# A change to a kernel

A Trainium2 kernel in raw Bass. Each change is traced through the code before it is run; then its result is given, and at the end why.

## The inputs

From the reference program:

~~~python
D_MODEL = 1024
BATCH = 1
SEQ = 256
DEPTH = 1
GRID_W = 64
CTX_LEN = 256
HEAD_DIM = 64
A_HEADS = 8
A_KV_HEADS = 2
A_GROUP = A_HEADS // A_KV_HEADS
A_WIDTH = A_HEADS * HEAD_DIM
B_HEADS = 4
B_V_DIM = 2 * HEAD_DIM
B_WIDTH = B_HEADS * B_V_DIM
N_BRANCH = 2
A_Q_COLS = A_HEADS * HEAD_DIM
A_KV_COLS = A_KV_HEADS * HEAD_DIM
B_QK_COLS = B_HEADS * 2 * HEAD_DIM
IN_SPLIT = [A_Q_COLS, A_KV_COLS, A_KV_COLS, B_QK_COLS, B_QK_COLS, B_WIDTH, D_MODEL, D_MODEL]
IN_COLS = sum(IN_SPLIT)
IN_OFFSETS = [int(v) for v in np.cumsum(IN_SPLIT)[:-1]]
ROPE_THETA = 10000.0
AXIS_PAIRS = HEAD_DIM // 4
Q_BLOCK = 128
N_EXPERTS = 32
TOP_K = 4
D_EXPERT = D_MODEL
SWIGLU_LIMIT = 7.0
SWIGLU_ALPHA = 1.702
MOE_BLOCK = 128
N_MOD = 6
EPS = 1e-6
SUBLN_EPS = 1e-5
N_HEADS_SB = 8
N_HEADS_FOX = 8
N_HEADS_MOBA = 8
BRANCH_WIDTH = 8 * HEAD_DIM
N_BRANCH_2 = 3
D_FF = 4 * D_MODEL
MOBA_BLOCK = 256
MOBA_TOPK = 3
MOBA_Q_CHUNK = 32
RMS_EPS = 1e-6
NEG_INF = -1e30
FORGET_BIAS_INIT = 2.0
def setup_inputs(seed=0):
    out = dict(first_inputs(seed))
    for name, value in second_inputs(seed + 1).items():
        if name != "x":
            out[name + "_2"] = value
    return out
def setup_inputs(seed=0):
    import zlib
    import numpy as np
    out = dict(_drawn_inputs(seed))
    spreads = {}
    factors = {'norm_attn': 4.557,
     'q_norm_a': 8.0,
     'k_norm_a': 8.0,
     'q_norm_b': 6.902,
     'k_norm_b': 7.443,
     'lambda_q1': 4.374,
     'lambda_q2': 181.104,
     'lambda_k2': 4.676,
     'subln_b': 3.871,
     'router_b': 3.994,
     'b_gate': 8.0,
     'b_up': 8.0,
     'b_down': 8.0,
     'norm_mix_2': 4.473,
     'norm_mlp_2': 9.299,
     'norm_final_2': 19.997}
    for name, (base, spread) in spreads.items():
        noise = np.random.default_rng([zlib.crc32(name.encode()), seed]).standard_normal(out[name].shape)
        drawn = base * np.exp(spread * noise) if base else spread * noise
        out[name] = __import__('jax').numpy.asarray(drawn.astype(out[name].dtype))
    for name, factor in factors.items():
        out[name] = (out[name] * factor).astype(out[name].dtype)
    return out
~~~

## The kernel

This version passes the check below. Parts that the changes do not touch are left out, as marked.

~~~python
import math
from contextlib import ExitStack
import numpy as np
import concourse.bass as bass
from concourse import mybir
F32 = mybir.dt.float32
I32 = mybir.dt.int32
ALU = mybir.AluOpType
ACT = mybir.ActivationFunctionType
AX = mybir.AxisListType
P = 128
T = 256
TT = T // P
CTX = 256
D = 1024
KC = D // P
HD = 64
# ... lines 18 to 20 left out
N_EXP, TOP_K = 32, 4
# ... lines 22 to 27 left out
RING = 6
RING2 = 4
CAP = 64
EG = 4
GROUPS = N_EXP // EG
BLK_EXP = 6
# ... lines 34 to 36 left out
W_GATE, W_OA, W_OB, W_OUT, W_MOE = 17, 21, 22, 23, 25
W_QKV2 = W_MOE + N_EXP * BLK_EXP
# ... lines 39 to 41 left out
W_UP2 = W_OUT2 + 2
W_DOWN2 = W_UP2 + 8
W_END = W_DOWN2 + 8
C_ID, C_SUF, C_STRICT, C_ULE, C_ONES, C_ADDT, C_ZERO, C_CMASK, C_NREL = (
# ... lines 46 to 69 left out
    both = np.repeat(cos, 2, axis=1)
# ... lines 71 to 77 left out
def two_blocks(nc, t, out):
    ctx = ExitStack()
    with ctx:
# ... lines 81 to 83 left out
        def sem(name):
            if name not in sems:
                sems[name] = ctx.enter_context(nc.semaphore(name))
            return sems[name]
# ... lines 88 to 93 left out
        g_moe = sb("g_moe", D)
# ... lines 95 to 100 left out
        ps_t = ctx.enter_context(nc.psum_tensor("ps", [P, 8 * 512], F32))
        def area(at, words):
            assert at + words <= ARENA
            return arena[:, at:at + words]
        def bank(b, n=512):
            return ps_t[:, 512 * b:512 * b + n]
# ... lines 107 to 114 left out
        ident = cst(C_ID)
# ... lines 116 to 202 left out
        hT2 = area(0, 2048).rearrange("p (j q) -> p j q", j=KC)
        Q2 = area(2048, 3072).rearrange("p (b c q) -> p b c q", b=3, c=4)
        K2 = area(8192, 3072).rearrange("p (b c k) -> p b c k", b=3, c=4)
        V2 = area(11264, 3072).rearrange("p (b t c) -> p b t c", b=3, t=TT)
        OT = area(14336, 3072).rearrange("p (b c q) -> p b c q", b=3, c=4)
# ... lines 208 to 210 left out
        P2 = area(18176, 768).rearrange("p (b w) -> p b w", b=2)
        PT2 = area(18944, 1536).rearrange("p (b w) -> p b w", b=4)
# ... lines 213 to 219 stand in the diff
        hid = area(6656, 8192).rearrange("p (j q) -> p j q", j=32)
        upc = [area(a, 1024).rearrange("p (t n) -> p t n", t=TT) for a in (19968, 14848)]
        upu, upv = area(20992, 256), area(21248, 256)
        up_a = [spare(n // 2)[:, 3072 + 512 * (n % 2):3584 + 512 * (n % 2)].rearrange("p (j q) -> p j q", j=4)
# ... lines 224 to 229 stand in the diff
            table, rest, last = {}, 0, {}
            for i in range(8):
                for n in UP_ORDER[i]:
# ... lines 233 to 235 left out
                    last[b] = 7 * i + UP_READ[i].index(n) + 1
            return table, last
        UP_BANK, UP_LAST = up_banks()
# ... lines 239 to 244 left out
        P_BANK = (None, 4, 5, 7, 6, 0, 1, 2)
        P_ORDER = (1, 2, 5, 6, 7, 4, 3)
        P_LAST = (1, 6, 5, 7, 2, 3, 4)
        def kind2(s):
            return ((2, 0, 1) if s < 6 else (0, 1, 2))[(s // 2) % 3]
# ... lines 250 to 256 stand in the diff
        loaded = [sem(f"block_loaded{s}") for s in range(RING)]
# ... lines 258 to 260 left out
        X["used"], X["before"] = block_used, W_MOE
        MRING = 8
# ... lines 263 to 274 left out
        def moe_loaded(k):
            s = MRING - 1 if k == ASIDE else moe_place(k) % MRING
            r = moe_ring(s)
            return sem(f"extra_loaded{s - 4}") if r is None else loaded[r]
# ... lines 279 to 283 left out
        loaded2 = [sem(f"block2_loaded{s}") for s in range(RING2)]
        used2 = sem("block2_used")
        block = ctx.enter_context(nc.Block())
        GROUP_BLOCKS = EG * BLK_EXP
        def weight_block(q, m, last=False):
# ... lines 289 to 293 left out
        def used_count(X, u, q, m, last=False):
            return u * GROUP_BLOCKS + (X["before"] + weight_block(q, m, last) + 2)
        def wq_view(i, cols=512):
            return slot(i)[:, 0:KC * cols].rearrange("p (j n) -> p j n", j=KC)
# ... lines 298 to 304 left out
        def ov_passes(e, n, body, before=None):
# ... lines 306 to 315 left out
        def _(sp_):
            passes = [None]
            def load(i, dst, src):
                j = i - W_QKV2
                if j >= RING2:
                    sp_.wait_ge(used2, j - RING2 + 1)
# ... lines 322 to 325 left out
                sp_.dma_start(dst, src).then_inc(loaded2[j % RING2] if j >= 0 else loaded[i % RING], 16)
# ... lines 327 to 350 left out
            def block_load(X, g, q, m, half, k):
                src = t[("w_gate", "w_up", "w_down")[m]][bass.ds(g * EG + q, 1), half * 512:half * 512 + 512, :]
                sp_.dma_start(moe_block(k).rearrange("p c n -> p (c n)"),
                              src.rearrange("e (p c) n -> p (e c n)", c=4)).then_inc(moe_loaded(k), 16)
            def expert_load(X, u, g, q, m, last=False):
                k = weight_block(q, m, last)
                for half in range(2):
                    sp_.wait_ge(X["used"], u * GROUP_BLOCKS + (X["before"] - MRING + k + half + 1))
# ... lines 359 to 364 left out
            def first_loads(X, u, first):
                for k in (0, 1, 2):
                    free = W_MOE - RING + k + 1 if first else u * GROUP_BLOCKS + (X["before"] - MRING + k + 2)
                    sp_.wait_ge(X["used"], free)
                    block_load(X, 0, 0, k // 2, k % 2, k)
                for k, (q, m) in ((4, (1, 0)), (6, (1, 1)), (8, (0, 2)), (10, (2, 0))):
                    for half in range(2):
# ... lines 372 to 374 left out
                        if n == 4 and first:
                            sp_.wait_ge(X["used"], W_MOE - RING + 4)
                        elif n in (7, 8) and first:
                            sp_.wait_ge(X["used"], W_MOE - RING + n - 2)
                        elif n > 8 and first:
                            sp_.wait_ge(X["used"], X["before"] - MRING + n)
                        elif not first:
                            sp_.wait_ge(X["used"], u * GROUP_BLOCKS + (X["before"] - MRING + n + 1))
# ... lines 383 to 436 left out
        def _(act):
# ... lines 438 to 444 left out
            act.activation(sigc, vec[:, V_C:V_C + 16], ACT.Sigmoid).then_inc(sem("sigc_done"), 1)
            def turned(i):
                act.wait_ge(sem("ht_tr"), 2 * i + 1)
                act.activation(hT[:, 0:4, P * i:P * i + P], bank(4 + 2 * (i % 2)).rearrange("p (j q) -> p j q", j=4),
                               ACT.Copy).then_inc(sem("ht_act"), 1)
            for i in range(4):
                act.wait_ge(sem(f"x_in{i}"), 16)
                src = xres[:, i, :] if i < 2 else ctx_in[:, i - 2, :]
# ... lines 453 to 495 left out
            for s in range(16):
# ... lines 497 to 509 left out
                else:
                    act.activation(VB[:, s - 12, :], b, ACT.Copy).then_inc(sem("proj_read"), 1)
# ... lines 512 to 524 left out
            def pt_out(k):
                act.wait_ge(sem("pt_done"), k + 1)
                b = bank(4 + k % 2)
                if k < 16:
# ... lines 529 to 531 left out
                    dst = pta(2 * (c % 2) + g)[:, :, P * qt:P * qt + P]
                    b = b.rearrange("p (k q) -> p k q", k=4)
                else:
                    act.wait_ge(sem("pv_done"), max(3, k - 16 + 1))
                    dst = ptb((k - 16) % 4)
                    b = b.rearrange("p (a b q) -> p a b q", a=2, b=2)
                act.activation(dst, b, ACT.Copy).then_inc(sem("pt_read"), 1)
            def pv_out(v):
                act.wait_ge(sem("pv_done"), v + 1)
                if v < 4:
                    act.activation(yaT[:, v, :], bank(6, T), ACT.Copy).then_inc(sem("pv_read"), 1)
                else:
                    act.activation(obuf[:, v - 4, :], bank(6, P), ACT.Copy).then_inc(sem("pv_read"), 1)
# ... lines 545 to 548 left out
            for k in range(24 + 1):
# ... lines 550 to 555 left out
                if gate_fill(k) is not None and gate_fill(k) % 2 == 1:
                    s = gate_fill(k) // 2
                    act.wait_ge(sem("gate_done"), s + 1)
                    act.activation(sig[:, s, :], bank(7), ACT.Copy).then_inc(sem("gate_read"), 1)
# ... lines 560 to 570 left out
            for s in range(8):
                act.activation(sig[:, s, :], sig[:, s, :], ACT.Sigmoid).then_inc(sem("sig_ready"), 1)
            for half in range(2):
                act.wait_ge(sem("ybt_done"), half + 1)
# ... lines 575 to 580 left out
            def norm_sum(dst, i, done, per):
                act.wait_ge(sem(done), per * (i + 1))
                act.activation(dst[:, i, :], xres[:, i, :], ACT.Square, accum_out=ss[:, i:i + 1]).then_inc(sem("ss_done"), 1)
# ... lines 584 to 613 left out
            def sigmoid_out(X, it, q):
                act.wait_ge(X["gate_min"], it * EG + (q + 1))
                act.activation(sbuf_, gbuf, ACT.Sigmoid, scale=ALPHA).then_inc(X["sig_done"], 1)
            def act_out(X, it, q):
                act.wait_ge(X["tr_done"], it * 5 + (q + 1 if q < 2 else q + 2))
                act.activation(actT, bank(3).rearrange("p (c f s) -> p c f s", c=4, f=2),
                               ACT.Copy).then_inc(X["tr_read"], 1)
            def group_act(X, it, u, last):
# ... lines 622 to 626 left out
                act.activation(WST, bank(3), ACT.Copy).then_inc(X["tr_read"], 1)
# ... lines 628 to 634 left out
            def pass_act(X, it0, u0, first):
                gather_out(X, it0)
                if first:
                    act.wait_ge(sem("bd_done"), 1)
                    act.activation(wtT[0:N_EXP, :], bank(3)[0:N_EXP, 0:T], ACT.Copy).then_inc(sem("bd_read"), 1)
# ... lines 640 to 650 left out
            def norm_out(i, tag, vcol):
                act.wait_ge(sem(tag + "_tr"), 2 * i + 1)
                for j in range(4):
                    last = act.activation(hT2[:, j, P * i:P * i + P], bank(4 + 2 * i)[:, P * j:P * j + P], ACT.Copy,
# ... lines 655 to 659 left out
                norm_out(i, "hx", V_NX2)
            def projected2(s):
# ... lines 662 to 675 stand in the diff
                    last = act.activation(K2[:, br, 2 * half:2 * half + 2, :],
                                          b.rearrange("p (c q) -> p c q", c=2), ACT.Copy)
                else:
                    last = act.activation(V2[:, br, half, :], b, ACT.Copy)
                last.then_inc(sem("proj2_read"), 1)
            for s in range(STICK_STEPS):
                projected2(s)
# ... lines 683 to 687 left out
            def stick_out(p):
                act.wait_ge(sem("pv2_done"), p + 1)
                act.activation(OT[:, 0, p, :], bank(6 + p % 2, T), ACT.Copy).then_inc(sem("ot_read"), 1)
            for p in range(4):
                act.wait_ge(sem("z_done"), p + 1)
# ... lines 693 to 696 left out
                act.activation(zs[:, 512:768].rearrange("p (h q) -> p h q", h=2), z[:, :, T:T + P],
                               ACT.Copy).then_inc(sem("z_read"), 1)
# ... lines 699 to 707 left out
                if p:
                    act.wait_ge(sem("pv2_done"), p)
# ... lines 710 to 712 left out
            def exps2(u):
                act.wait_ge(sem("mx2_done"), u + 1)
                for qt in range(2):
                    c0, n = (0, P) if qt == 0 else (P, T)
                    last = act.activation(P2[:, u % 2, c0:c0 + n], P2[:, u % 2, c0:c0 + n], ACT.Exp,
                                          bias=nmax[:, 2 * (u % 4) + qt:2 * (u % 4) + qt + 1],
                                          accum_out=lsum[:, 2 * (u % 4) + qt:2 * (u % 4) + qt + 1])
                last.then_inc(sem("ex2_done"), 1)
            def pt2_out(u):
                act.wait_ge(sem("pt2_done"), u + 1)
# ... lines 723 to 754 stand in the diff
                norm_sum(xn3, i, "x4_done", 2)
        @block.vector
        def _(dve):
            roots = [0]
            def mean_square(dst, sums, n, eps):
                dve.tensor_scalar(dst, sums, 1.0 / n, eps, ALU.mult, ALU.add).then_inc(sem("mean_ready"), 1)
# ... lines 761 to 777 left out
            for i in range(4):
# ... lines 779 to 782 left out
                src = xres[:, i, :] if i < 2 else ctx_in[:, i - 2, :]
                dve.tensor_scalar(xn4[:, i, :], src, rstd[:, i:i + 1], None, ALU.mult).then_inc(sem("xn_done"), 1)
# ... lines 785 to 819 left out
            for u in range(12):
# ... lines 821 to 831 left out
                src = raw[:, u % 2, 0:n].rearrange("p (h d) -> p h d", d=HD)
# ... lines 833 to 883 left out
            def normalise(k):
# ... lines 885 to 890 left out
                else:
# ... lines 892 to 898 left out
                    dve.scalar_tensor_tensor(prob[:, n % 4, :], prob[:, n % 4, :], linv[:, n:n + 1],
                                             prob[:, (n + 1) % 4, :], ALU.mult, ALU.subtract).then_inc(sem("pn_done"), 1)
# ... lines 901 to 926 left out
            def norm_tile(dst, i, sums, name):
                dve.wait_ge(sem("ss_done"), sums + i + 1)
                inverse_rms(rstd[:, i:i + 1], ss[:, i:i + 1], D, EPS)
                dve.drain()
                dve.tensor_scalar(dst[:, i, :], xres[:, i, :], rstd[:, i:i + 1], None, ALU.mult).then_inc(sem(name), 1)
# ... lines 932 to 1020 left out
            def gate_dve(X, u, q):
                dve.wait_ge(X["used"], used_count(X, u, q, 0))
# ... lines 1023 to 1026 left out
            def up_dve(X, it, u, q):
                dve.wait_ge(X["sig_done"], it * EG + (q + 1))
                dve.tensor_tensor(tbuf, gbuf, sbuf_, ALU.mult)
                dve.wait_ge(X["used"], used_count(X, u, q, 1))
# ... lines 1031 to 1039 left out
            def y_out(X, u, q, last=False):
                dve.wait_ge(X["used"], used_count(X, u, q, 2, last))
# ... lines 1042 to 1134 left out
            dve.scalar_tensor_tensor(fsm[:, 64:80], fsm[:, 0:16], 0.0, fsm[:, 48:64], ALU.min, ALU.subtract)
# ... lines 1136 to 1140 left out
            strict = cst(C_STRICT).unsqueeze(1).broadcast_to([P, 2, P])
            addt = cst(C_ADDT).unsqueeze(1).broadcast_to([P, 2, P])
# ... lines 1143 to 1148 stand in the diff
                    dve.wait_ge(sem("w_done"), p)
                dve.scalar_tensor_tensor(te, zs, -1.0, zs, ALU.mult, ALU.min).then_inc(sem("t_done"), 1)
# ... lines 1151 to 1159 left out
                dve.tensor_tensor(te, zs, ps_t[:, 2048:2048 + 768], ALU.subtract).then_inc(sem("s_read"), 1)
                dve.drain()
# ... lines 1162 to 1167 stand in the diff
                if u < 8:
                    dve.wait_ge(sem("cb_done"), u + 1)
# ... lines 1170 to 1180 left out
                dve.wait_ge(sem("sc2_done"), u + 1)
# ... lines 1182 to 1191 left out
                dve.tensor_scalar(nmax[:, m0:m0 + 2], linv[:, 16 + m0:18 + m0], -1.0, None,
                                  ALU.mult).then_inc(sem("mx2_done"), 1)
            def normalise2(u):
                m0 = 2 * (u % 4)
                dve.wait_ge(sem("ex2_done"), u + 1)
                dve.reciprocal(linv[:, m0:m0 + 2], lsum[:, m0:m0 + 2])
                dve.drain()
                for qt in range(2):
                    c0, n = (0, P) if qt == 0 else (P, T)
# ... lines 1201 to 1211 stand in the diff
                    dve.wait_ge(sem("g2_read"), 4 * n + s + 1)
                    dve.wait_ge(sem("l2_done"), 4 * n + s + 1)
                    if n == 0:
                        dve.tensor_tensor(m, bank(4 + s), sig2(n, s), ALU.mult).then_inc(sem("l2_read"), 1)
                    else:
                        dve.tensor_tensor(mt2, bank(4 + s), sig2(n, s), ALU.mult).then_inc(sem("l2_read"), 1)
                        dve.drain()
                        dve.tensor_tensor(m, m, mt2, ALU.add)
# ... lines 1220 to 1258 stand in the diff
                           hid[:, 4 * i:4 * i + 2, P:T], hid[:, 4 * i + 2:4 * i + 4, P:T],
                           [quarter_sums(i)[0][:, n] for n in range(4)]).then_inc(sem("tokens_ready"), 1)
            for step in up_sums(0):
                pass
            def x3_add(tt, hh):
                dve.wait_ge(sem("wo2_done"), 2 * tt + hh + 1)
                xx = xres[:, tt, 512 * hh:512 * hh + 512]
                dve.tensor_tensor(xx, bank(2 * tt + hh), xx, ALU.add).then_inc(sem("x3_done"), 1)
# ... lines 1267 to 1271 left out
            x3_add(1, 1)
# ... lines 1273 to 1290 stand in the diff
                elif n == 5:
                    last = dve.tensor_tensor(upv, p, upu, ALU.add)
                elif n == 7:
                    dve.tensor_tensor(c22, p, upv, ALU.add)
                    last = dve.tensor_tensor(upu, p, upu, ALU.add)
                elif n == 3:
# ... lines 1297 to 1299 left out
                last.then_inc(sem("up2_read"), 1)
# ... lines 1301 to 1306 left out
            for i in range(8):
                sums = up_sums(i + 1) if i < 7 else down_sums(0)
# ... lines 1309 to 1314 left out
            for i in range(1, 8):
                if i >= 2:
                    dve.wait_ge(used2, W_DOWN2 - W_QKV2 + i - 1)
# ... lines 1318 to 1346 left out
            dve.tensor_tensor(x21, x21, p4, ALU.subtract).then_inc(sem("x4_done"), 2)
# ... lines 1348 to 1355 left out
        def _(pe):
            def ready(i):
                j = i - W_QKV2
                if j >= 0:
                    pe.wait_ge(loaded2[j % RING2], 16 * (j // RING2 + 1))
                else:
                    pe.wait_ge(loaded[i % RING], 16 * (i // RING + 1))
            owed = [False]
            used_now = [block_used]
            def used():
                owed[0] = True
            def tell_used(first):
                if owed[0]:
                    first.then_inc(used_now[0], 1)
                owed[0] = False
# ... lines 1371 to 1399 left out
            def mod_transpose(n):
# ... lines 1401 to 1403 left out
                src = (modp2 if n else modp)[:, n % 2, :]
# ... lines 1405 to 1450 left out
            for s in range(16):
# ... lines 1452 to 1455 left out
                dst = bank(s % 4)
# ... lines 1457 to 1651 left out
            def halves(X, u, q, m, dst, stationary, last=False, between=None):
                for half in range(2):
# ... lines 1654 to 1663 left out
                    mm.then_inc(X["used"], 1)
# ... lines 1665 to 1779 left out
            def by_feature(dst, w, c0, src, chunks):
                for c in range(2):
                    last = product(dst[:, T * c:T * c + T],
                                   [(w[:, j, c0 + P * c:c0 + P * c + P], src[:, j, :]) for j in range(chunks)])
                return last
# ... lines 1785 to 1793 stand in the diff
                    pe.wait_ge(sem("hx_dve"), s + 1)
# ... lines 1795 to 1801 stand in the diff
                if half:
                    used()
                last.then_inc(sem("proj2_done"), 1)
            for s in range(STICK_STEPS):
                project2(s)
# ... lines 1807 to 1823 left out
            def stick_scores(p):
# ... lines 1825 to 1829 left out
                last.then_inc(sem("z_done"), 1)
            pe.wait_ge(sem("proj2_read"), STICK_STEPS)
            stick_scores(0)
            suffix = cst(C_SUF)
            for p in range(4):
# ... lines 1835 to 1848 left out
                if p >= 2:
                    pe.wait_ge(sem("ot_read"), p - 1)
# ... lines 1851 to 1858 left out
                last.then_inc(sem("pv2_done"), 1)
            def scores2(u):
                br, c = 1 + u // 8, u % 8 // 2
                if u < 8:
# ... lines 1863 to 1871 left out
                    last.then_inc(sem("cb_done"), 2)
                if u:
                    pe.wait_ge(sem("mx2_done"), u)
                if c == 0:
                    pe.wait_ge(sem("proj2_read"), 6 * br + 4)
                for r, c0, c1, key, q in head_pair(Q2[:, br, c, :], K2[:, br, c, :]):
# ... lines 1878 to 1880 left out
                        last = pe.matmul(bank(2 + r)[:, P:P + T], q[:, P:T], key, start=True, stop=True)
# ... lines 1882 to 1905 stand in the diff
                for d0, s0 in ((0, 0), (P, P), (2 * P, 2 * P)):
                    last = pe.transpose(bank(4)[:, d0:d0 + P], P2[:, u % 2, s0:s0 + P], ident)
# ... lines 1908 to 1916 stand in the diff
                ready(W_BR2 + n)
# ... lines 1918 to 1923 stand in the diff
                    last.then_inc(sem("l2_done"), 1)
            pe.wait_ge(sem("g2_read"), 12)
# ... lines 1926 to 1931 left out
            def up_product(i, n):
                j0, tile, source = {1: (0, 0, None), 2: (4, 0, None), 3: (4, 1, up_a[3]), 4: (4, 1, None),
                                    5: (0, 1, up_a[0]), 6: (0, 0, up_a[1]), 7: (0, 0, up_a[2])}[n]
                w, (t2, t3, t4) = wq_view(W_UP2 + i), up_b(i)
                b = {1: w[:, 0:4, 0:T], 2: w[:, 4:8, 0:T], 3: w[:, 4:8, T:2 * T], 4: t4, 5: w[:, 0:4, T:2 * T],
                     6: t2, 7: t3}[n]
# ... lines 1938 to 1944 stand in the diff
                if i >= 2:
                    pe.wait_ge(sem("hid_done"), 2 * (i - 1))
                for half in range(2):
                    for c in range(2):
                        for tt in range(TT):
                            f = 2 * half + c
                            last = pe.transpose(bank(4 + 2 * (i % 2) + half)[:, T * c + P * tt:T * c + P * tt + P],
                                                upc[i % 2][:, tt, P * f:P * f + P], ident)
                    last.then_inc(sem("up2_turned"), 1)
            for i in range(8):
                ready(W_UP2 + i)
                for m, n in enumerate(UP_ORDER[i]):
                    if i == 0:
# ... lines 1958 to 1960 left out
                        if n == 4:
                            norm_transpose(xn3, 1, "hy")
                            pe.wait_ge(sem("hy_act"), 2)
# ... lines 1964 to 1972 stand in the diff
                used()
            for i in range(8):
                ready(W_DOWN2 + i)
                pe.wait_ge(sem("hid_done"), 2 * i + 2)
                w = w4_view(W_DOWN2 + i)
                sa, (t2, t3, t4) = quarter_sums(i)
                def hidden(c, tt):
                    return hid[:, 4 * i + c, P * tt:P * tt + P]
                terms = {
# ... lines 1982 to 1984 left out
                    4: lambda c: (hidden(2 + c, 1), t4[:, c]),
                    5: lambda c: (sa[:, 0, c], w[:, c, 512:1024]),
                    6: lambda c: (sa[:, 1, c], t2[:, c]),
                    7: lambda c: (sa[:, 2, c], t3[:, c]),
# ... lines 1989 to 1998 stand in the diff
                        a, b = terms[n](c)
                        last = pe.matmul(bank(P_BANK[n]), a, b, start=i == 0 and c == 0, stop=i == 7 and c == 1)
                        tell_used(last)
# ... lines 2002 to 2040 left out
~~~

## The check

Each version is built for the chip and then run in the instruction-level simulator with its race detector on. The run must end, and the outputs must be finite and agree with the reference within bounds. A version can fail by a data race, a semaphore race, a deadlock, NaN or inf, wrong values, a read of memory that it has not written, or a refusal by the build. The simulator fills memory that was never written with NaN and refuses most reads of bytes that still belong to an earlier tile. The race detector takes semaphore waits and drains, with what follows from them, as order. Queue order serves between TensorE's matmuls and transposes, except in the row-tile case below; on another engine it does not order a compute instruction's write after an earlier compute instruction's read, whatever the distance. It also counts as data races, when nothing orders them, two engines on one PSUM bank and 32-partition quadrant, reads included; two matmuls from different row tiles of one tiling mode into one bank and quadrant; and two Pool instructions in which different Q7 cores both read or both write the same 16 partitions, the cores being counted from each operand's start partition. A wait on an engine's compute instruction covers its earlier compute instructions. Most reads of SBUF or PSUM bytes last written under another tensor's name are refused, padding included.

## Change 1, to the kernel above

~~~diff
--- before.py
+++ after.py
@@ -213,7 +213,7 @@
         fsm = area(21248, 128)
         ckeys = area(7936, 256)
         def sig2(n, q):
-            k = 4 * (n % 2) + q
+            k = 4 * n + q
             return area(5120 + 512 * k if k < 6 else 2048 + 512 * (k - 6), 512)
         mixT = area(8192, 2048).rearrange("p (j q) -> p j q", j=KC)
         mt2 = area(11264, 512)
@@ -224,6 +224,16 @@
                 for n in range(4)]
         def up_b(i):
             return [spare(i % 2)[:, 1024 * n:1024 * n + 1024].rearrange("p (j c) -> p j c", j=4) for n in range(3)]
+        UNITS = 8
+        UNIT_A, UNIT_B = (1, 2, 6, 7), (5, 3, 4)
+        TURNED = (0, 2, 3, 4, 5, 6, 7)
+        W_UNIT = W_QKV2 + 7
+        unit_c = [area(a, 1024).rearrange("p (t n) -> p t n", t=TT) for a in (11264, 8192)]
+        unit_p1, unit_u, unit_v = (g_moe[:, T * n:T * n + T] for n in range(3))
+        def unit_done(u, n):
+            return 7 * u + (UNIT_A + UNIT_B).index(n) + 1
+        def unit_out(u):
+            return V2[:, 2] if u == 1 else unit_c[TURNED.index(u) % 2]
         UP_ORDER = [(1, 2, 4, 6, 5, 7, 3)] + 7 * [(1, 2, 6, 5, 7, 3, 4)]
         UP_READ = [(1, 2, 6, 5, 7, 4, 3)] + 7 * [(1, 2, 6, 5, 7, 3, 4)]
         def up_banks():
@@ -250,7 +260,7 @@
         STICK_STEPS = 6
         TURN_STEP = 14
         def step_bank(s):
-            return s % 4 if s < STICK_STEPS else s % 2 if s < 28 else s - 26
+            return s % 4 if s < STICK_STEPS else s % 2
         def filler_step(u):
             return TURN_STEP + u - u // 8 if u < 16 and u % 8 < 7 else None
         block_used = sem("block_used")
@@ -662,14 +672,7 @@
                 br, kind, half = s // 6, kind2(s), s % 2
                 act.wait_ge(sem("proj2_done"), s + 1)
                 b = bank(step_bank(s))
-                if s >= 18:
-                    n, q = (s - 18) // 4, (s - 18) % 4
-                    if (n, q) == (1, 1):
-                        act.wait_ge(sem("cb_done"), 8)
-                    if (n, q) == (1, 2):
-                        act.wait_ge(sem("z_done"), 4)
-                    last = act.activation(sig2(n, q), b, ACT.Copy)
-                elif kind == 0:
+                if kind == 0:
                     last = act.activation(Q2[:, br, 2 * half:2 * half + 2, :],
                                           b.rearrange("p (c q) -> p c q", c=2), ACT.Copy, scale=HD ** -0.5)
                 elif kind == 1:
@@ -723,32 +726,80 @@
                 if u >= 4:
                     act.wait_ge(sem("pv2_done"), 4 + (u - 4) // 2 + 1)
                 act.activation(PT2[:, u % 4, :], bank(4, 384), ACT.Copy).then_inc(sem("pt2_read"), 1)
-            for u in range(16 + 2):
-                if u < 16:
-                    exps2(u)
-                if 0 <= u - 1 < 16:
+            def ot_out(v):
+                act.wait_ge(sem("pv2_done"), 4 + v + 1)
+                act.activation(OT[:, 1 + v // 4, v % 4, :], bank(6, T), ACT.Copy).then_inc(sem("ot_read"), 1)
+            def unit_copy(u, n):
+                act.wait_ge(sem("up2_done"), unit_done(u, n))
+                dst = {1: unit_p1, 6: unit_u, 5: unit_v, 3: unit_out(u)[:, 0, T:2 * T]}[n]
+                act.activation(dst, bank(0, T), ACT.Copy).then_inc(sem("unit_copied"), 1)
+            def unit_turned(t, half):
+                act.wait_ge(sem("up2_turned"), 2 * t + half + 1)
+                src = bank(7 if t < 6 else 2 + half)
+                if t == 0:
+                    last = act.activation(K2[:, 2, 2 * half:2 * half + 2, :], src.rearrange("p (c q) -> p c q", c=2),
+                                          ACT.Copy)
+                else:
+                    n, q = (t - 1) // 2, 2 * ((t - 1) % 2) + half
+                    if (n, q) == (1, 1):
+                        act.wait_ge(sem("cb_done"), 8)
+                    if (n, q) == (1, 2):
+                        act.wait_ge(sem("z_done"), 4)
+                    if (n, q) == (2, 0):
+                        act.wait_ge(sem("sc2_done"), 16)
+                    last = act.activation(sig2(n, q), src, ACT.Copy)
+                last.then_inc(sem("proj2_read"), 1)
+            def sigmoid2(n, q):
+                act.activation(sig2(n, q), sig2(n, q), ACT.Sigmoid).then_inc(sem("g2_read"), 1)
+            exps2(0)
+            for u in range(16):
+                s = filler_step(u)
+                if u:
                     pt2_out(u - 1)
-                if filler_step(u) and filler_step(u) < 26:
-                    projected2(filler_step(u))
-                if u >= 2 and u % 2 == 1:
-                    v = (u - 3) // 2
-                    act.wait_ge(sem("pv2_done"), 4 + v + 1)
-                    act.activation(OT[:, 1 + v // 4, v % 4, :], bank(6 + v % 2, T),
-                                   ACT.Copy).then_inc(sem("ot_read"), 1)
+                if u >= 3 and u % 2 == 1:
+                    ot_out((u - 3) // 2)
+                k = (s - TURN_STEP) // 2 if s else None
+                if s and s % 2 == 0:
+                    unit_copy(k, 1)
+                elif s:
+                    unit_copy(k, 5)
+                    if k - 1 in TURNED:
+                        unit_turned(TURNED.index(k - 1), 0)
+                if u + 1 < 16:
+                    exps2(u + 1)
+                if s and s % 2 == 0:
+                    unit_copy(k, 6)
+                elif s:
+                    unit_copy(k, 3)
+                    if k - 1 in TURNED:
+                        unit_turned(TURNED.index(k - 1), 1)
+            pt2_out(15)
+            unit_copy(7, 1)
+            for q in range(2):
+                sigmoid2(0, q)
+            unit_copy(7, 6)
+            sigmoid2(0, 2)
+            ot_out(7)
+            unit_copy(7, 5)
+            unit_turned(5, 0)
+            unit_copy(7, 3)
+            unit_turned(5, 1)
+            sigmoid2(0, 3)
+            for q in range(2):
+                sigmoid2(1, q)
+            for half in range(2):
+                unit_turned(6, half)
             act.drain()
-            for n in range(2):
-                for q in range(4):
-                    act.activation(sig2(n, q), sig2(n, q), ACT.Sigmoid).then_inc(sem("g2_read"), 1)
+            for q in range(2):
+                sigmoid2(1, 2 + q)
             for q in range(4):
-                act.wait_ge(sem("proj2_done"), 26 + q + 1)
-                act.wait_ge(sem("l2_read"), q + 1)
-                act.activation(sig2(2, q), bank(q), ACT.Sigmoid).then_inc(sem("g2_read"), 1)
+                sigmoid2(2, q)
             norm_sum(xn3, 0, "x3_done", 2)
             norm_out(0, "hy", V_NM2)
             norm_sum(xn3, 1, "x3_done", 2)
             norm_out(1, "hy", V_NM2)
             for s in range(16):
-                act.wait_ge(sem("up2_turned"), s + 1)
+                act.wait_ge(sem("up2_turned"), 2 * len(TURNED) + s + 1)
                 act.activation(hid[:, 2 * s:2 * s + 2, :].rearrange("p j q -> p (j q)"), bank(4 + s % 4),
                                ACT.Copy).then_inc(sem("hid_done"), 1)
             for i in range(TT):
@@ -1143,6 +1194,40 @@
             def diagonals(a):
                 return (a[:, 0:512].rearrange("p (h q) -> p h q", h=2)[:, :, 0:P],
                         a[:, 512:768].rearrange("p (h q) -> p h q", h=2))
+            def weight_sums(i, quarters, out, minus=False):
+                (b11, b12, b21, b22), (t2, t3, t4) = quarters, out
+                j = i - W_QKV2
+                dve.wait_ge(loaded2[j % RING2], 16 * (j // RING2 + 1))
+                dve.tensor_tensor(t3, b22, b12, ALU.subtract)
+                dve.drain()
+                yield
+                dve.tensor_tensor(b12, b12, b11, ALU.subtract)
+                dve.drain()
+                yield
+                dve.tensor_tensor(t2, b22, b12, ALU.subtract)
+                dve.drain()
+                yield
+                dve.tensor_tensor(t4, *((b21, t2) if minus else (t2, b21)), ALU.subtract).then_inc(sem("sums_ready"), 1)
+                yield
+            def token_sums(a11, a12, a21, a22, out):
+                s1, s2, s3, s4 = out
+                dve.drain()
+                dve.tensor_tensor(s1, a21, a22, ALU.add)
+                dve.drain()
+                dve.tensor_tensor(s2, s1, a11, ALU.subtract)
+                dve.drain()
+                dve.tensor_tensor(s3, a11, a21, ALU.subtract)
+                last = dve.tensor_tensor(s4, a12, s2, ALU.subtract)
+                return last
+            def feature_quarters(i):
+                w = wq_view(i)
+                return w[:, 0:4, 0:T], w[:, 0:4, T:2 * T], w[:, 4:8, 0:T], w[:, 4:8, T:2 * T]
+            def feature_sums():
+                token_sums(hT2[:, 0:4, 0:P], hT2[:, 4:8, 0:P], hT2[:, 0:4, P:T], hT2[:, 4:8, P:T],
+                           up_a).then_inc(sem("tokens_ready"), 1)
+            def unit_sums(u):
+                return weight_sums(W_UNIT + u, feature_quarters(W_UNIT + u), up_b(u), True) if u < UNITS else iter(())
+            first_unit = unit_sums(0)
             for p in range(4):
                 dve.wait_ge(sem("z_read"), p + 1)
                 if p:
@@ -1162,6 +1247,12 @@
                 for d in diagonals(te):
                     last = dve.tensor_tensor(d, d, addt, ALU.add)
                 last.then_inc(sem("d_done"), 1)
+                if p == 0:
+                    dve.wait_ge(sem("hx_act"), 2)
+                    feature_sums()
+                if p >= 2:
+                    next(first_unit)
+                    next(first_unit)
             zmask = const[:, C_ZERO:C_ZERO + T]
             def scores2(u):
                 cm = CM[:, u % 2]
@@ -1201,11 +1292,35 @@
                     last = dve.tensor_scalar(P2[:, u % 2, c0:c0 + n], P2[:, u % 2, c0:c0 + n],
                                              linv[:, m0 + qt:m0 + qt + 1], None, ALU.mult)
                 last.then_inc(sem("pn2_done"), 1)
+            def unit_part(u, n):
+                dve.wait_ge(sem("up2_done"), unit_done(u, n))
+                dve.wait_ge(sem("unit_copied"), 4 * u + (1 if n == 2 else 3))
+                c = unit_out(u)
+                dst, add = {2: (c[:, 0, 0:T], unit_p1), 7: (c[:, 1, T:2 * T], unit_v), 4: (c[:, 1, 0:T], unit_u)}[n]
+                dve.tensor_tensor(dst, bank(1, T), add, ALU.add).then_inc(sem("up2_read"), 1)
             scores2(0)
+            sums = None
             for u in range(16):
+                s = filler_step(u)
                 if u + 1 < 16:
                     scores2(u + 1)
-                normalise2(u)
+                k = (s - TURN_STEP) // 2 if s else None
+                if s and s % 2 == 0:
+                    sums = unit_sums(k + 1)
+                    normalise2(u)
+                    unit_part(k, 2)
+                elif s:
+                    unit_part(k, 7)
+                    normalise2(u)
+                else:
+                    normalise2(u)
+                if s:
+                    next(sums, None)
+                    next(sums, None)
+                if s and s % 2:
+                    unit_part(k, 4)
+            for n in (2, 7, 4):
+                unit_part(7, n)
             for n in range(3):
                 for s in range(4):
                     m = mixT[:, 2 * s:2 * s + 2, :].rearrange("p j q -> p (j q)")
@@ -1220,39 +1335,12 @@
                         dve.drain()
             dve.drain()
             dve.sem_inc(sem("mix_done"), 1)
-            def weight_sums(i, quarters, out):
-                (b11, b12, b21, b22), (t2, t3, t4) = quarters, out
-                j = i - W_QKV2
-                dve.wait_ge(loaded2[j % RING2], 16 * (j // RING2 + 1))
-                dve.tensor_tensor(t3, b22, b12, ALU.subtract)
-                dve.drain()
-                yield
-                dve.tensor_tensor(b12, b12, b11, ALU.subtract)
-                dve.drain()
-                yield
-                dve.tensor_tensor(t2, b22, b12, ALU.subtract)
-                dve.drain()
-                yield
-                dve.tensor_tensor(t4, t2, b21, ALU.subtract).then_inc(sem("sums_ready"), 1)
-                yield
             def up_sums(i):
-                w = wq_view(W_UP2 + i)
-                return weight_sums(W_UP2 + i, (w[:, 0:4, 0:T], w[:, 0:4, T:2 * T], w[:, 4:8, 0:T], w[:, 4:8, T:2 * T]),
-                                   up_b(i))
+                return weight_sums(W_UP2 + i, feature_quarters(W_UP2 + i), up_b(i))
             def down_sums(i):
                 w = w4_view(W_DOWN2 + i)
                 return weight_sums(W_DOWN2 + i, (w[:, 0:2, 0:512], w[:, 0:2, 512:1024], w[:, 2:4, 0:512],
                                                  w[:, 2:4, 512:1024]), quarter_sums(i)[1])
-            def token_sums(a11, a12, a21, a22, out):
-                s1, s2, s3, s4 = out
-                dve.drain()
-                dve.tensor_tensor(s1, a21, a22, ALU.add)
-                dve.drain()
-                dve.tensor_tensor(s2, s1, a11, ALU.subtract)
-                dve.drain()
-                dve.tensor_tensor(s3, a11, a21, ALU.subtract)
-                last = dve.tensor_tensor(s4, a12, s2, ALU.subtract)
-                return last
             def mlp_sums(i):
                 dve.wait_ge(sem("hid_done"), 2 * i + 2)
                 token_sums(hid[:, 4 * i:4 * i + 2, 0:P], hid[:, 4 * i + 2:4 * i + 4, 0:P],
@@ -1273,18 +1361,17 @@
             norm_tile(xn3, 1, 8, "hy_xn")
             norm_out(1, "hy", V_NM2)
             dve.wait_ge(sem("hy_act"), 2)
-            token_sums(hT2[:, 0:4, 0:P], hT2[:, 4:8, 0:P], hT2[:, 0:4, P:T], hT2[:, 4:8, P:T],
-                       up_a).then_inc(sem("tokens_ready"), 1)
+            feature_sums()
             def up_part(i, n):
                 c = upc[i % 2]
                 c11, c12, c21, c22 = c[:, 0, 0:T], c[:, 0, T:2 * T], c[:, 1, 0:T], c[:, 1, T:2 * T]
                 p = bank(UP_BANK[i, n][0], T)
-                dve.wait_ge(sem("up2_done"), 7 * i + UP_ORDER[i].index(n) + 1)
+                dve.wait_ge(sem("up2_done"), 7 * UNITS + 7 * i + UP_ORDER[i].index(n) + 1)
                 if n == 1:
                     last = dve.tensor_copy(upu, p)
                 elif n == 2:
                     if i >= 2:
-                        dve.wait_ge(sem("up2_turned"), 2 * (i - 1))
+                        dve.wait_ge(sem("up2_turned"), 2 * len(TURNED) + 2 * (i - 1))
                     last = dve.tensor_tensor(c11, p, upu, ALU.add)
                 elif n == 6:
                     last = dve.tensor_tensor(upu, p, upu, ALU.add)
@@ -1785,9 +1872,7 @@
             def project2(s):
                 kind, half = kind2(s), s % 2
                 i = W_QKV2 + s // 2
-                if s >= 28:
-                    pe.wait_ge(sem("mx2_done"), 16)
-                elif s >= 4:
+                if s >= 4:
                     pe.wait_ge(sem("proj2_read"), s - 3 if s < STICK_STEPS else s - 1)
                 if s < 2:
                     pe.wait_ge(sem("hx_act"), s + 1)
@@ -1795,7 +1880,7 @@
                 ready(i)
                 w = wq_view(i)
                 b = bank(step_bank(s))
-                if kind < 2 or s >= 18:
+                if kind < 2:
                     last = by_feature(b, w, T * half, hT2, KC)
                 else:
                     last = product(b, [(hT2[:, j, P * half:P * half + P], w[:, j, :]) for j in range(KC)])
@@ -1882,24 +1967,90 @@
                 last.then_inc(sem("sc2_done"), 2)
             def weighted2(v):
                 pe.wait_ge(sem("pt2_read"), 2 * v + 2)
-                pe.wait_ge(sem("ot_read"), 4 + v - 1)
+                pe.wait_ge(sem("ot_read"), 4 + v)
                 br = 1 + v // 4
-                if v % 4 == 0:
+                if v == 0:
                     pe.wait_ge(sem("proj2_read"), 6 * br + 6)
+                if v == 4:
+                    pe.wait_ge(sem("up2_read"), 6)
+                    pe.wait_ge(sem("unit_copied"), 8)
                 for kc in range(2):
                     for hh in range(2):
                         h = 2 * (v % 4) + hh
                         pt = PT2[:, (2 * v + hh) % 4, :]
-                        dst = bank(6 + v % 2, T)[64 * hh:64 * hh + 64, :]
+                        dst = bank(6, T)[64 * hh:64 * hh + 64, :]
                         last = pe.matmul(dst if kc == 0 else dst[:, P:T], V2[:, br, kc, HD * h:HD * h + HD],
                                          pt[:, 0:T] if kc == 0 else pt[:, T:T + P], start=kc == 0, stop=kc == 1)
                 last.then_inc(sem("pv2_done"), 1)
+            def unit_product(u, n):
+                j0, tile, source = {1: (0, 0, None), 2: (4, 0, None), 3: (4, 1, up_a[3]), 4: (4, 1, None),
+                                    5: (0, 1, up_a[0]), 6: (0, 0, up_a[1]), 7: (0, 0, up_a[2])}[n]
+                w, (t2, t3, t4) = wq_view(W_UNIT + u), up_b(u)
+                b = {1: w[:, 0:4, 0:T], 2: w[:, 4:8, 0:T], 3: w[:, 4:8, T:2 * T], 4: t4, 5: w[:, 0:4, T:2 * T],
+                     6: t2, 7: t3}[n]
+                a = hT2[:, j0:j0 + 4, P * tile:P * tile + P] if source is None else source
+                if n == 1:
+                    ready(W_UNIT + u)
+                if n in (1, 2):
+                    if u == 0:
+                        pe.wait_ge(sem("proj2_read"), TURN_STEP + n - 2)
+                    elif n == 1:
+                        pe.wait_ge(sem("unit_copied"), 4 * u)
+                    else:
+                        pe.wait_ge(sem("up2_read"), 3 * u)
+                elif n in (6, 5, 3):
+                    pe.wait_ge(sem("unit_copied"), 4 * u + {6: 1, 5: 2, 3: 3}[n])
+                    if n == 6:
+                        pe.wait_ge(sem("sums_ready"), u + 1)
+                        pe.wait_ge(sem("tokens_ready"), 1)
+                else:
+                    pe.wait_ge(sem("up2_read"), 3 * u + {7: 1, 4: 2}[n])
+                dst = bank(0 if n in (1, 6, 5, 3) else 1, T)
+                for j in range(4):
+                    last = pe.matmul(dst, a[:, j, :], b[:, j, :], start=n in (1, 2, 7) and j == 0,
+                                     stop=j == 3, skip_group_check=n not in (1, 2, 7))
+                    if j == 0:
+                        tell_used(last)
+                last.then_inc(sem("up2_done"), 1)
+                if n == 4:
+                    used()
+            def unit_turn(t, half):
+                u = TURNED[t]
+                pe.wait_ge(sem("up2_read"), 3 * u + 3)
+                pe.wait_ge(sem("unit_copied"), 4 * u + 4)
+                if t == 6:
+                    pe.wait_ge(sem("mx2_done"), 16)
+                elif (t, half) == (0, 0):
+                    pe.wait_ge(sem("ot_read"), 4)
+                else:
+                    pe.wait_ge(sem("proj2_read"), TURN_STEP + 2 * t + half)
+                b = bank(7 if t < 6 else 2 + half)
+                for c in range(2):
+                    for tt in range(TT):
+                        f = 2 * half + c
+                        last = pe.transpose(b[:, T * c + P * tt:T * c + P * tt + P],
+                                            unit_out(u)[:, tt, P * f:P * f + P], ident)
+                last.then_inc(sem("up2_turned"), 1)
+            def unit_half(s):
+                u = (s - TURN_STEP) // 2
+                if s % 2 == 0:
+                    for n in UNIT_A:
+                        unit_product(u, n)
+                    return
+                t = TURNED.index(u - 1) if u - 1 in TURNED else None
+                unit_product(u, 5)
+                if t is not None:
+                    unit_turn(t, 0)
+                unit_product(u, 3)
+                if t is not None:
+                    unit_turn(t, 1)
+                unit_product(u, 4)
             scores2(0)
             for u in range(16):
                 if u % 2 and u + 1 < 16:
                     scores2(u + 1)
                 if filler_step(u):
-                    project2(filler_step(u))
+                    unit_half(filler_step(u))
                 pe.wait_ge(sem("pn2_done"), u + 1)
                 if u:
                     pe.wait_ge(sem("pt2_read"), u)
@@ -1908,9 +2059,9 @@
                 last.then_inc(sem("pt2_done"), 1)
                 if u >= 2 and u % 2 == 0:
                     weighted2(u // 2 - 1)
-            project2(28)
+            unit_half(28)
             weighted2(7)
-            project2(29)
+            unit_half(29)
             pe.wait_ge(sem("pt2_read"), 16)
             pe.wait_ge(sem("ot_read"), 12)
             for n in range(3):
@@ -1918,6 +2069,9 @@
                 for s in range(4):
                     if n:
                         pe.wait_ge(sem("l2_read"), 4 * (n - 1) + s + 1)
+                    if n == 0 and s == 2:
+                        unit_turn(6, 0)
+                        unit_turn(6, 1)
                     last = by_feature(bank(4 + s), w4_view(W_BR2 + n), T * s, OT[:, n], 4)
                     if s == 3:
                         used()
@@ -1938,7 +2092,7 @@
                 a = hT2[:, j0:j0 + 4, P * tile:P * tile + P] if source is None else source
                 at, free = UP_BANK[i, n]
                 if free:
-                    pe.wait_ge(sem("up2_read"), free)
+                    pe.wait_ge(sem("up2_read"), 3 * UNITS + free)
                 product(bank(at, T), [(a[:, j, :], b[:, j, :]) for j in range(4)]).then_inc(sem("up2_done"), 1)
             def up_turn(i):
                 pe.wait_ge(sem("sq_done"), i + 1)
@@ -1964,9 +2118,9 @@
                             pe.wait_ge(sem("hy_dve"), 2)
                             pe.wait_ge(sem("x3_done"), 4)
                         if n == 6:
-                            pe.wait_ge(sem("tokens_ready"), 1)
+                            pe.wait_ge(sem("tokens_ready"), 2)
                     if m == 2:
-                        pe.wait_ge(sem("sums_ready"), i + 1)
+                        pe.wait_ge(sem("sums_ready"), UNITS + i + 1)
                     up_product(i, n)
                     if i and m == 1:
                         up_turn(i - 1)
@@ -1989,10 +2143,10 @@
                 }
                 for m, n in enumerate(P_ORDER if i < 7 else P_LAST):
                     if m == (2 if i < 7 else 1):
-                        pe.wait_ge(sem("sums_ready"), 8 + i + 1)
-                        pe.wait_ge(sem("tokens_ready"), 1 + i + 1)
+                        pe.wait_ge(sem("sums_ready"), UNITS + 8 + i + 1)
+                        pe.wait_ge(sem("tokens_ready"), 2 + i + 1)
                     if i == 0 and P_BANK[n] in UP_LAST and P_BANK[n] < 4:
-                        pe.wait_ge(sem("up2_read"), UP_LAST[P_BANK[n]])
+                        pe.wait_ge(sem("up2_read"), 3 * UNITS + UP_LAST[P_BANK[n]])
                     if i == 0 and P_BANK[n] >= 4:
                         pe.wait_ge(sem("hid_done"), 9 + P_BANK[n])
                     for c in range(2):
~~~

### Trace

1. Hunks in the diff's order.
 - `sig2`: index becomes `4 * n + q`, 12 slots instead of 8.
 - New names: `UNIT_A`, `UNIT_B`, `TURNED`, `unit_c` at 11264 and 8192, `unit_p1/u/v` inside `g_moe`.
 - `step_bank`: loses its s >= 28 case.
 - ACT `projected2`: loses its gate case.
 - ACT main loop: rewritten with `unit_copy`, `unit_turned`, `ot_out` (bank 6 only) and `sigmoid2`.
 - DVE: `weight_sums` and `token_sums` move up; `unit_sums` and `unit_part` are new; the `up2_done`/`up2_turned` offsets shift.
 - PE: `project2` is trimmed; `weighted2` uses bank 6 only; `unit_product` (banks 0, 1) and `unit_turn` (bank 7, or banks 2 and 3 for t = 6) are new; semaphore offsets shift by 3 or 1 per unit, that of `tokens_ready` by 1 in all.

2. Is the seven-product arithmetic right? Bank 0 holds P1, then P1+P6 (`unit_u`), then +P5 (`unit_v`), then +P3, which is c12. Bank 1 holds P2 (+`unit_p1` = c11), then P7 with `start` (+`unit_v` = c22), then +P4 (+`unit_u` = c21). P4 has to be subtracted, and `(b21, t2) if minus` negates t4, so the sum comes out. PSUM accumulation follows the rule of the Trainium skill's PSUM page: the first matmul of each group has `start` (n = 1, 2, 7), and later ones add where the bits are set. n = 6, 5 and 3 stay alone in bank 0, so no other group clears their bits.

3. Generator and semaphore counts. `first_unit` takes two `next` at p = 2 and two at p = 3; the fourth gives `sums_ready` = 1. Later units take two at an even step and two at an odd one. Each unit gives 7 `up2_done`, 4 `unit_copied` and 3 `up2_read`. The later offsets `7 * UNITS`, `3 * UNITS`, `UNITS + i + 1` and 2 for `tokens_ready` match. `up2_turned` reaches 14 after seven turns, as `2 * len(TURNED)` says.

4. Does the first trip stall? PE u=0: n=1 waits `proj2_read` 13, n=2 waits 14, and steps 0 to 13 supply them. n=6 waits `unit_copied` 1, which ACT gives after `exps2(0)`. n=7 waits `up2_read` 1; DVE reaches `unit_part(0, 2)` after `scores2(1)` and `normalise2(0)`, whose `ex2_done` 1 exists. At u=1, n=5 waits copy 2, n=3 copy 3, n=4 `up2_read` 2; ACT and DVE issue these in matching order. No cycle.

5. Middle trip, u=3 (s=17, k=1, t=0). PE: product 5, `unit_turn(0, 0)` after `ot_read` 4, product 3, `unit_turn(0, 1)` after `proj2_read` 15. ACT: `unit_copy(1, 5)`, `unit_turned(0, 0)` (inc 15), `exps2(4)`, `unit_copy(1, 3)`, `unit_turned(0, 1)` (inc 16). PE's `scores2(4)` stands at the head of u=3, so `exps2(4)` gets its `mx2_done`. `scores2(8)` needs `proj2_read` 16, present by then. Steps u=7 and u=15 have no filler on any of the three engines.

6. Memory reuse. `unit_c[0]` is `V2[:, 0]` and `unit_c[1]` is `K2[:, 0]`; stick matmuls read them earlier on PE, and DVE and ACT write only after a later PE `up2_done`. `mt2` at 11264 overlaps the output of unit 7, but it is written at n = 1, after an `l2_done` that follows `unit_turn(6, ...)`. `sig2(1, 1)` (7680 to 8192) overlaps `ckeys` and waits `cb_done` 8; `sig2(1, 2)` waits `z_done` 4; `sig2(2, 0)` falls on Q2 branch 1 and waits `sc2_done` 16. The omitted definition of `spare` is not guessed at.

7. ACT sigmoids before the drain: does `sigmoid2(0, 0)` read an ACT write with nothing between? `unit_turned(1, 0)` raises `proj2_read` to 17. PE `unit_turn(1, 1)` waits 17, and ACT later waits its `up2_turned`. The same chain covers each sigmoid before `act.drain()`: `sigmoid2(1, 1)`, written with inc 22, is covered by `unit_turn(4, 0)`. The rest follow the drain.

8. Bank 7 at the handover. `unit_turn` fills bank 7 for t < 6, and ACT empties it in `unit_turned`. Reuse inside the run is guarded by `pe.wait_ge(sem("proj2_read"), TURN_STEP + 2 * t + half)`; for (5, 1) that is 25, which shows (5, 0) has been read. The read of (5, 1) raises it to 26. Who waits for 26? For t = 6 the branch is `if t == 6: pe.wait_ge(sem("mx2_done"), 16)`, and the `proj2_read` wait is in the `else`, so it is skipped.

9. The next write of bank 7 is `last = by_feature(bank(4 + s), w4_view(W_BR2 + n), T * s, OT[:, n], 4)` with n = 0, s = 3. PE waits between `unit_turn(5, 1)` and this are:
 - `pt2_read` 16: before `unit_copy(7, 1)` on ACT.
 - `ot_read` 12: `ot_out(7)`, before `unit_copy(7, 5)`.
 - `up2_read` 23 and 24: DVE parts of unit 7, which wait at most `unit_copied` 31.
 - `unit_copied` 32: `unit_copy(7, 3)`.
 - `mx2_done` 16: DVE, earlier.
 - `ready(W_BR2)`: a load; its slot release comes from PE's own `used2`.
 `if n:` excludes the `l2_read` wait at n = 0.

10. Does `unit_copied` 32 cover the read? ACT order is `unit_copy(7, 5)`, `unit_turned(5, 0)`, `unit_copy(7, 3)`, `unit_turned(5, 1)`. A wait covers earlier ACT instructions, and the read of (5, 1) is the one after. So ACT's read of bank 7, all quadrants, and PE's matmul into the same bank have no order. Formerly bank 7 was last read by the OT copy of v = 7, which `ot_read` 12 covered; moving `ot_out` to bank 6 took that cover away. The body of `product` is left out, but it serves generic operands and nothing printed gives it an ACT wait.

11. Remaining places. Banks 2 and 3 for t = 6 are free after `mx2_done` 16. Bank 4 is covered by `pt2_read` 16 and bank 6 by `ot_read` 12. ACT's `unit_turned(6, ...)` adds no order for bank 7 either, as PE does not wait for it before s = 3. The `weighted2` wait `4 + v` suits the single bank 6.

12. Weighing: the sums, counts and slot reuse trace clean, and no wait cycle appears. One access is unordered on every schedule: PE writes bank 7 at n = 0, s = 3 against ACT's `unit_turned(5, 1)` read. Physically the PE passes through two turns and three projections first, so values may be right, but the detector counts waits, not distance. The forecast is a data race on PSUM bank 7.

Verdict before the run: it fails with a data race (chance of passing: 6 in 100).

### Result

The version failed with a data race.

~~~text
PsumBankConflict: PSUM bank conflict (core 0): PE WRITE(ps) and the earlier Activation READ(ps) both use PSUM bank 7, partitions 0-31, and nothing orders them: the earlier instruction is Activation instruction #507 and engine PE is only synchronized with Activation instructions through #506.
Prior Instruction I-1888 : ACT Activation wait:S[up2_turned]>=12 out=[dt.float32@arena_set+3584:[[21504, 128], [1, 512]]] in=[dt.float32@ps_set+3584:[[4096, 128], [1, 512]], 0, 1, 0] func=ActivationFunctionType.Copy  update:S[proj2_read]++1
Current Instruction I-7763 :  PE Matmult out=[dt.float32@ps_set+3584:[[4096, 128], [1, 256]]] in=[dt.float32@arena_set+14336:[[21504, 128], [1, 256]], dt.float32@ring_set+17152:[[24576, 128], [1, 128]]] start_tensor_calc=True stop_tensor_calc=False tile_size=(128, 128) tile_position=(0, 0) 
~~~

## Trying a fix

Steps 8 to 10 found it: Activation instruction #507, waiting `up2_turned` >= 12, is `unit_turned(5, 1)`; the PE Matmult is the bank 7 projection at n = 0, s = 3. PE reached only #506, `unit_copy(7, 3)`. A wait for `proj2_read` 26 is missing before that projection.

~~~diff
--- before.py
+++ after.py
@@ -2073,4 +2073,6 @@
                         unit_turn(6, 0)
                         unit_turn(6, 1)
+                    if n == 0 and s == 3:
+                        pe.wait_ge(sem("proj2_read"), TURN_STEP + 12)
                     last = by_feature(bank(4 + s), w4_view(W_BR2 + n), T * s, OT[:, n], 4)
                     if s == 3:
~~~

`TURN_STEP + 12` is 26, the count that `unit_turned(5, 1)` itself brings, so the bank 7 read is ordered first. PE has issued the turn it needs, so no cycle forms. The increments 27 and 28 come later on ACT, in order after the counted ones. Banks 2 and 3 are later guarded by `g2_read` 12. What remains is a second fault in left-out lines such as `spare`, which the first could hide. Chance of passing: 87 in 100.

The patched version passed the check.

The run confirms that the wait orders the bank 7 read before the projection, and the check finds no second fault behind it; it was a simulator run, not a chip run. This is a cure, and it gives up only the overlap of that projection with the read. Putting `unit_turned(5, 1)` before `unit_copy(7, 3)` on ACT would be another mend, untried, because `unit_copied` 32 would then cover the read.

## Why change 1 failed

The rule is in the message and in the PSUM page of the Trainium skill: two engines on one bank and quadrant need an order between them, and the hardware does not arbitrate. In the kernel before change 1, bank 7's preceding reader was the OT copy of v = 7, which `ot_read` 12 covered. The hazard is real on a chip; whether the two accesses overlap there, after two turns and three projections on PE, is not run.

The trace in hindsight. The forecast before the first run was right. Steps 8 to 10 decided it: the skipped `else`, the list of PE waits, and `unit_copied` 32 ending one ACT instruction short of the read.

Step 10 rested partly on the unprinted body of `product`; the message settles that it adds no such ACT wait.

To carry over. When a change gives a PSUM bank a new last reader, find that read's own semaphore count and check that the next writer comes after a wait that covers it: a wait for that count, for a later compute instruction of the reader's engine, or for something that is itself ordered after the read. A wait met by the reader engine's preceding instruction does not cover it, and a branch for the final trip may skip the wait that the other trips have.
